# A change to a kernel

A Trainium2 kernel in raw Bass. Each change is traced through the code before it is run; then its result is given, and at the end why.

## The inputs

From the reference program:

~~~python
D_MODEL = 1024
BATCH = 1
SEQ = 128
DEPTH = 1
DEC_BATCH = 1
DEC_SEQ = 512
PAST_LEN = 256
GRID_W = 64
D_CONV = 512
CONV_K = 31
D_MLSTM = 512
N_HEADS = 4
HEAD_DIM = D_MLSTM // N_HEADS
CHUNK = 64
N_GROUPS = 4
EXPERTS_PER_GROUP = 4
N_EXPERTS = N_GROUPS * EXPERTS_PER_GROUP
TOP_K_IN_GROUP = 2
D_EXPERT = 256
N_ADA = 6
EPS = 1e-6
N_IN = 2 * D_CONV + 4 * D_MLSTM + 4 * N_HEADS + 2 * D_MODEL
kernel_name = 'hybrid_conv_mlstm_hmoe_diffusion_step'
_drawn_inputs = setup_inputs
def setup_inputs(seed: int = 0) -> dict:
    key = jax.random.key(seed)
    ks = jax.random.split(key, 32)
    nrm = lambda k, shape, s: jax.random.normal(k, shape, jnp.float32) * s
    D = D_MODEL
    f_bias = jnp.linspace(3.0, 6.0, N_HEADS, dtype=jnp.float32)
    gate_sel = jnp.array([0.0, 1.0], jnp.float32)[None, None, :, None]
    b_gates = nrm(ks[12], (DEPTH, 2, 2, N_HEADS), 0.1) + gate_sel * f_bias
    return {
        'x_prompt': nrm(ks[0], (BATCH, SEQ, D), 1.0),
        'x_sample': nrm(ks[1], (DEC_BATCH, DEC_SEQ, D), 1.0),
        'state_C': nrm(ks[2], (DEC_BATCH, DEPTH, 2, N_HEADS, HEAD_DIM, HEAD_DIM), 0.3),
        'state_n': nrm(ks[3], (DEC_BATCH, DEPTH, 2, N_HEADS, HEAD_DIM), 0.3),
        'state_m': nrm(ks[4], (DEC_BATCH, DEPTH, 2, N_HEADS), 0.5),
        'c': nrm(ks[5], (DEC_BATCH, D), 1.0),
        'c_ctx': nrm(ks[6], (D,), 1.0),
        'norm1_g': 1.0 + nrm(ks[7], (DEPTH, D), 0.05),
        'w_ada': nrm(ks[8], (DEPTH, D, N_ADA * D), 0.5 * D ** -0.5),
        'b_ada': nrm(ks[9], (DEPTH, N_ADA * D), 0.02),
        'w_in': nrm(ks[10], (DEPTH, D, N_IN), D ** -0.5),
        'b_in': nrm(ks[11], (DEPTH, N_IN), 0.02),
        'b_gates': b_gates,
        'w_dw': nrm(ks[13], (DEPTH, CONV_K, D_CONV), CONV_K ** -0.5),
        'b_dw': nrm(ks[14], (DEPTH, D_CONV), 0.02),
        'conv_ln_g': 1.0 + nrm(ks[15], (DEPTH, D_CONV), 0.05),
        'conv_ln_b': nrm(ks[16], (DEPTH, D_CONV), 0.02),
        'w_conv_out': nrm(ks[17], (DEPTH, D_CONV, D), D_CONV ** -0.5),
        'mlstm_hn_g': 1.0 + nrm(ks[18], (DEPTH, D_MLSTM), 0.05),
        'w_mlstm_out': nrm(ks[19], (DEPTH, D_MLSTM, D), D_MLSTM ** -0.5),
        'w_o': nrm(ks[20], (DEPTH, D, D), D ** -0.5),
        'norm2_g': 1.0 + nrm(ks[21], (DEPTH, D), 0.05),
        'w_rg': nrm(ks[22], (DEPTH, D, N_GROUPS), D ** -0.5),
        'b_rg': nrm(ks[23], (DEPTH, N_GROUPS), 0.01),
        'w_re': nrm(ks[24], (DEPTH, D, N_EXPERTS), D ** -0.5),
        'b_re': nrm(ks[25], (DEPTH, N_EXPERTS), 0.01),
        'w_e_gate': nrm(ks[26], (DEPTH, N_EXPERTS, D, D_EXPERT), D ** -0.5),
        'w_e_up': nrm(ks[27], (DEPTH, N_EXPERTS, D, D_EXPERT), D ** -0.5),
        'w_e_down': nrm(ks[28], (DEPTH, N_EXPERTS, D_EXPERT, D), D_EXPERT ** -0.5),
        'norm_final_g': 1.0 + nrm(ks[29], (D,), 0.05),
    }
def setup_inputs(seed=0):
    import zlib
    import numpy as np
    out = dict(_drawn_inputs(seed))
    spreads = {}
    factors = {'state_C': 8.0,
     'state_n': 8.0,
     'state_m': 8.0,
     'b_dw': 8.0,
     'conv_ln_g': 6.649,
     'conv_ln_b': 7.014,
     'mlstm_hn_g': 8.0,
     'norm2_g': 2.88,
     'b_rg': 8.0,
     'b_re': 7.197}
    for name, (base, spread) in spreads.items():
        noise = np.random.default_rng([zlib.crc32(name.encode()), seed]).standard_normal(out[name].shape)
        drawn = base * np.exp(spread * noise) if base else spread * noise
        out[name] = __import__('jax').numpy.asarray(drawn.astype(out[name].dtype))
    for name, factor in factors.items():
        out[name] = (out[name] * factor).astype(out[name].dtype)
    return out
~~~

## The kernel

This version passes the check below. Parts that the changes do not touch are left out, as marked.

~~~python
from contextlib import ExitStack
import concourse.bass as bass
from concourse import mybir
P = 128
D = 1024
KT = D // P
TP, TL = 128, 512
T = TP + TL
NT = T // P
HALF = T // 2
H, HD = 4, 128
DI = H * HD
# ... lines 13 to 21 left out
YW = UW - 2 * PADW
NE, GE, NG = 16, 4, 4
# ... lines 24 to 29 left out
NS = NB + NB % 2
FILL = (NS - NE) // 2
CH = 2048
RING = 4
NGRP, GRP = 4, 32
NRAW_ADA = 8
# ... lines 36 to 42 left out
MUL, ADD, SUB, MAX, MIN = ALU.mult, ALU.add, ALU.subtract, ALU.max, ALU.min
V_CTX, V_C, V_G1, V_BSH, V_BSC, V_BA, V_BGA, V_BQ, V_BK, V_BV, V_BO, V_BMA, V_BMB, V_BDW, V_LG, V_LB, V_HN, NV = (
    0, 8, 16, 24, 32, 40, 44, 48, 52, 56, 60, 64, 72, 80, 84, 88, 92, 96)
C_A, C_GA, C_Q, C_K, C_V, C_O, C_IF = 0, 512, 1024, 1536, 2048, 2560, 3072
# ... lines 47 to 71 left out
UNITS = units()
G0 = len(UNITS)
WCOL = {"a": C_A, "ga": C_GA, "q": C_Q, "k": C_K, "v": C_V, "o": C_O, "gma": C_MA, "gmb": C_MB}
ZKINDS = tuple(WCOL)
def psum_tiles():
    out, by_unit = [], []
    for kind, i in UNITS:
# ... lines 79 to 83 left out
            if kind == "v" and i == 0:
                mine = [("gate", 0)] + mine
# ... lines 86 to 92 stand in the diff
def halved(g):
    return sum(kind != "ada" for kind, _ in UNITS[:g + 1])
# ... lines 95 to 101 stand in the diff
def chunk_order(first):
    return [0, 1, 2, 3, 4] if first == 0 else [0, 4, 3, 2, 1]
def build(nc, a, out):
    top = ExitStack()
    block_stack = ExitStack()
    def sem(name):
        return top.enter_context(nc.semaphore(name))
    def keep(name, shape, dt=F32):
        return top.enter_context(nc.sbuf_tensor(name, shape, dt))
# ... lines 111 to 114 left out
    ident = keep("ident", [P, P])
    identb = keep("identb", [P, P], BF16)
    ones = keep("ones", [P, P])
    onesb = keep("onesb", [P, P], BF16)
    mask = keep("mask", [P, 2, P], BF16)
    vcol = keep("vcol", [P, NV])
    taps = keep("taps", [P, CK * CT])
    cs = keep("cs", [P, KT, GRP])
    pick = keep("pick", [P, GRP])
    modrow = keep("modrow", [P, 256])
    sh1 = keep("sh1", [P, KT, 2])
    sc1 = keep("sc1", [P, KT, 2])
    gbias = keep("gbias", [64, 4])
    m0 = keep("m0", [64, 1])
    rms = keep("rms", [P, 32])
    bqs = keep("bqs", [P, CT])
    lgs = keep("lgs", [P, CT])
    K = 1024
    spans = []
    def place(name, at, shape, dt=F32):
        with ExitStack() as s:
            if at:
                s.enter_context(nc.sbuf_tensor(f"gap_{name}", [P, int(at)], mybir.dt.uint8))
            t = s.enter_context(nc.sbuf_tensor(name, shape, dt))
        return t
    w_h = place("w_h", 138 * K, [P, RING, CH], F32R)
    w_l = place("w_l", 170 * K, [P, RING, CH], F32R)
    w_raw = place("w_raw", 170 * K, [P, RING, CH])
    w_more = place("w_more", 138 * K, [P, RING, CH])
    hh = place("hh", 0, [P, KT, T], F32R)
    hl = place("hl", 20 * K, [P, KT, T], F32R)
    qt = place("qt", 40 * K, [P, H, T])
    kt = place("kt", 50 * K, [P, H, T])
    ktok = place("ktok", 60 * K, [P, H, NT, HD])
    VT0 = 70 * K
    vtok = place("vtok", VT0, [P, H, NT, HD + 1])
    SG0 = 80 * K + 256
    sga = place("sga", SG0, [P, KT, T])
# ... lines 153 to 159 stand in the diff
    pt = place("pt", SM0 + 4352, [P, 2, P])
    kw = place("kw", SM0 + 5376, [P, 2, P])
    st = place("st", SM0 + 6400, [P, T])
    cn = place("cn", SM0 + 8960, [P, 2, HD + 1])
    inter = place("inter", SM0 + 8960 + 1056, [P, HD + 1])
    num = place("num", SM0 + 8960 + 1056 + 544, [P, NT, HD + 1])
    dn = place("dn", SM0 + 8960 + 1056 + 544 + 2592, [P, 3, NT])
    cn0 = place("cn0", SM0 + 13248, [P, 2, HD + 1])
    cout = place("cout", SM0 + 13248 + 1056, [P, HD + 1])
# ... lines 169 to 174 stand in the diff
    lsq = place("lsq", SM0 + 6144, [P, 2, YW])
    hsq = place("hsq", 50 * K, [P, H * NT, HD])
    hrs = place("hrs", SM0 + 12288, [P, 3, H * NT])
    junk = place("junk", SG0, [P, NT, D])
    x5 = place("x5", 40 * K, [P, NT, D])
# ... lines 180 to 184 left out
    xt = place("xt", SG0, [P, KT, T])
    sgt = place("sgt", 40 * K, [P, 2, T])
    at = place("at", 45 * K, [P, 2, T])
    vt = place("vt", SG0, [P, 2, T])
    gz = place("gz", SG0 + 5 * K, [P, 6, T])
# ... lines 190 to 246 left out
    psum = top.enter_context(nc.psum_tensor("psum", [P, 8, 512], F32))
# ... lines 248 to 250 left out
    c_in, lo_early = sem("c_in"), sem("lo_early")
    more_in = [sem(f"more_in{i}") for i in range(RING)]
    state_in = [sem(f"state_in{i}") for i in range(2)]
    raw_in = [sem(f"raw_in{i}") for i in range(RING)]
    consts = sem("consts")
    down_in = [sem(f"down_in{i}") for i in range(2)]
    hi_done = sem("hi_done")
# ... lines 258 to 260 left out
    z_done = sem("z_done")
    z_free = sem("z_free")
    act_step = sem("act_step")
    dve_step = sem("dve_step")
    pe_start, cols_done = sem("pe_start"), sem("cols_done")
    x_ss, x_inv, x_rstd, x_scaled = sem("x_ss"), sem("x_inv"), sem("x_rstd"), sem("x_scaled")
    xt_turned, xt_free = sem("xt_turned"), sem("xt_free")
    zeroed, cs_done, pick_done = sem("zeroed"), sem("cs_done"), sem("pick_done")
    gate_in, wg_hi, wg_lo = sem("gate_in"), sem("wg_hi"), sem("wg_lo")
    tiny_done = sem("tiny_done")
    mod_st = sem("mod_st")
    h_hi, h_lo = sem("h_hi"), sem("h_lo")
    h_mod = sem("h_mod")
    u_done = sem("u_done")
    turn_done, turn_free = sem("turn_done"), sem("turn_free")
# ... lines 276 to 287 left out
        sem(n) for n in ("hn_inv", "hn_rstd", "hn_scaled", "hn_pe", "hmt_done"))
    o_done = sem("o_done")
    conv_step, ln_pe, ln_cent, ln_sq, ln_inv, ln_rstd, ln_norm, ln_y = (
        sem(n) for n in ("conv_step", "ln_pe", "ln_cent", "ln_sq", "ln_inv", "ln_rstd", "ln_norm", "ln_y"))
# ... lines 292 to 301 left out
        sem(n) for n in ("h2_ss", "h2_inv", "h2_rstd", "h2_dve", "h2_pe", "h2_ev", "lg_done"))
# ... lines 303 to 310 left out
        sem(n) for n in ("gu_done", "sil_done", "act_done", "at_done", "a_hi", "a_lo"))
# ... lines 312 to 315 left out
        sem(n) for n in ("f_scaled", "f_both", "f_gated", "f_sum", "f_ss", "f_inv", "f_rstd", "f_out"))
# ... lines 317 to 337 left out
    def head_psum(h):
        at = (6, 4)[h % 2] * 512
# ... lines 340 to 380 left out
    def routing(dve, then):
# ... lines 382 to 399 left out
        then(dve.scalar_tensor_tensor(out=plane(10, GE), in0=plane(9, GE), scalar=NEG, in1=plane(7, GE), op0=MUL, op1=ADD))
# ... lines 401 to 412 left out
        incl, base, blk, place_in = r1[:, 10, 0:NE], r1[:, 10, NE:2 * NE], full(11), full(12)
# ... lines 414 to 420 left out
        then(dve.scalar_tensor_tensor(out=base, in0=base, scalar=float(NE - 1), in1=iota[:, 0:NE], op0=ADD, op1=SUB))
        wide = lambda ap: ap.unsqueeze(1).to_broadcast([P, NT, NE])
        then(dve.tensor_tensor(blk, q, wide(base), ADD))
        then(dve.scalar_tensor_tensor(out=blk, in0=q, scalar=0.0, in1=blk, op0=ALU.is_gt, op1=MUL))
        then(dve.tensor_tensor(blk, blk, wide(iota[:, 0:NE]), ADD))
        then(dve.scalar_tensor_tensor(out=place_in, in0=q, scalar=-float(CAP), in1=pos, op0=MUL, op1=ADD))
        hots2 = r1[:, 13:15, :].rearrange("p i (t e) -> p i t e", t=NT)
        prod = r1[:, 15:17, :].rearrange("p i (t e) -> p i t e", t=NT)
        both = lambda ap: ap.unsqueeze(1).to_broadcast([P, 2, NT, NE])
# ... lines 430 to 440 left out
        for i in range(2):
            ins = dve.tensor_tensor(ob[:, i, :, 1, :], obh[:, i, :, :], over(iota[:, 0:NT], NS), MUL)
# ... lines 443 to 445 left out
        then(dve.scalar_tensor_tensor(out=r1[:, 17, 0:NS], in0=r1[:, 16, NS:2 * NS], scalar=float(P), in1=r1[:, 16, 0:NS],
                                      op0=MUL, op1=ADD))
        dve.tensor_copy(slot_i[:, :], r1[:, 17, 0:NS]).then_inc(slots, 1)
        then(dve.scalar_tensor_tensor(out=pair_of(6), in0=pair_of(2), scalar=float(CAP), in1=pair_of(4), op0=MUL, op1=ADD))
# ... lines 450 to 476 left out
    def experts_pool(pool):
# ... lines 478 to 492 left out
        def body(j, ahead, last=False):
            for s in range(2):
# ... lines 495 to 500 left out
                pool.tensor_tensor(down_l[s][:, 0, :], down_raw[s][:, 0, :], down_h[:, s, :].bitcast(F32),
                                   SUB).then_inc(d_lo, 1)
# ... lines 503 to 514 left out
        for t in range(NT):
            for i, buf in enumerate((ya, yb)):
                pool.indirect_dma_start(out=buf[:, t, :], out_offset=None, in_=y_d,
                                        in_offset=bass.IndirectOffsetOnAxis(ap=row_i[:, t, i:i + 1], axis=0),
                                        bounds_check=NS * CAP - 1).then_inc(yg_in[t], 16)
# ... lines 520 to 525 stand in the diff
        for g in LOAD_ORDER:
            kind, i = UNITS[g]
            src = wsrc(kind, i)
            if RING <= g < NRAW_ADA:
                sp.dma_start(chunk(w_more, g % RING, src.shape[1]), src).then_inc(more_in[g % RING], 16)
                continue
# ... lines 532 to 537 stand in the diff
                             a["x_sample"][0, (n % (NT - 1)) * P:(n % (NT - 1) + 1) * P, :]).then_inc(y_st[n % 2], 16)
            if g >= NRAW_ADA + RING and UNITS[g - RING][0] == "ada":
                ada = UNITS[g - RING][1]
                sp.wait_ge(z_free, TILE_AT["ada", ada] + 1)
                for v in range(2):
                    sp.dma_start(mod_d[NGRP * v:NGRP * (v + 1), (ada - 8) * 256:(ada - 7) * 256],
                                 modrow[v:P:GRP, :]).then_inc(mod_st, 16)
        def gate_up(s, b, pick, first):
            for c, name in enumerate(("w_e_gate", "w_e_up")):
# ... lines 547 to 549 left out
                else:
                    sp.wait_ge(gu_done, b - 1)
                sp.dma_start(chunk(w_raw, slot, KT), pick(a[name], "(p k) n -> p k n")).then_inc(raw_in[slot], 16)
        def down_weights(s, b, pick, first):
            if not first:
                sp.wait_ge(e_used, b - 1)
            sp.dma_start(chunk(down_raw[s], 0, 2), pick(a["w_e_down"], "(k p) n -> p k n")).then_inc(down_in[s], 16)
# ... lines 557 to 592 left out
    def _(pool):
# ... lines 594 to 612 left out
        pool.affine_select(out=mask[:, 1, :], in_=mask[:, 1, :], compare_op=ALU.is_ge, fill=NEG, base=0,
                           pattern=[[-1, P]], channel_multiplier=1).then_inc(consts, 1)
        for g in range(NRAW_ADA, LOW_BY_DVE[0]):
            if g == UNIT_AT["v", 0] - 1:
                pool.wait_ge(h_lo, KT)
                pool.memset(gz[0:64, 5, :], 1.0).then_inc(consts, 1)
                pool.wait_ge(consts, 15)
                pool.memset(gz[0:32, 5, 0:T:P], 0.0).then_inc(consts, 1)
                pool.memset(gz[32:64, 5, P - 1:T:P], 0.0).then_inc(consts, 1)
                pool.wait_ge(consts, 17)
            if UNITS[g][0] == "ada" or g in EARLY_LOW:
                continue
            pool.wait_ge(hi_done, halved(g))
            pool.tensor_tensor(w_l[:, g % RING, :], w_raw[:, g % RING, :], w_h[:, g % RING, :].bitcast(F32),
                               SUB).then_inc(lo_done, 1)
        experts_pool(pool)
    @block.tensor
    def _(pe):
        def turn(dst, src, n=P):
            return pe.transpose(dst, src, ident[0:n, 0:n])
        pe.wait_ge(consts, 2)
        pe.wait_ge(c_in, 32)
        turn(psum[:, 7, 128:144], vrow[0:16, :], 16).then_inc(pe_start, 1)
        pe.wait_ge(cs_done, 1)
        def turn_vectors():
# ... lines 638 to 643 stand in the diff
                n = 2 * t + q
# ... lines 645 to 663 stand in the diff
                pe.wait_ge(h_lo, k + 1)
                for x, (w, r) in enumerate(((wh(k), hh), (wh(k), hl), (wl(k), hh))):
                    for q in range(2):
                        mm = pe.matmul(psum[:, p + q, 0:HALF], w, r[:, k, q * HALF:(q + 1) * HALF],
                                       start=(k == 0 and x == 0), stop=(k == KT - 1 and x == 2))
                if hook:
                    hook(k)
# ... lines 671 to 676 stand in the diff
            if n:
                pe.wait_ge(turn_free, n)
            src = vt[:, h % 2, :] if kind == "v" else kt[:, h, :]
            for t in range(NT):
                mm = turn(flat[:, 4 * 512 + t * P:4 * 512 + (t + 1) * P], src[:, t * P:(t + 1) * P])
            mm.then_inc(turn_done, 1)
        def gates_turn():
            pe.wait_ge(gate_rows, 1)
            pe.wait_ge(turn_free, 2 * H)
# ... lines 686 to 688 left out
            for t in range(NT):
                turn(psum[:, 6, t * 64:(t + 1) * 64], gz[0:64, 3, t * P:(t + 1) * P], 64)
            for ci, (h, d) in enumerate(CHAINS):
                col = 64 + 32 * d + h
                mm = pe.matmul(psum[:, 7, ci * NT:(ci + 1) * NT], ident[64:128, col:col + 1].to_broadcast([64, P]),
                               gz[64:128, 4, (0 if d else P - 1):T:P], start=True, stop=True)
            mm.then_inc(gate_pe, 1)
        def exponents(ci):
# ... lines 697 to 706 stand in the diff
            if ci:
                pe.wait_ge(num_done, NT * ci)
# ... lines 709 to 750 left out
        def channel_sums(n):
            for c in range(CT):
                if n == 0:
                    pe.wait_ge(hmt_done, H)
                    pe.wait_ge(conv_step, CK * CT)
                    src = conv[:, accp(c), 0:YW]
                else:
                    pe.wait_ge(ln_sq, c + 1)
                    src = lsq[:, c % 2, :]
# ... lines 760 to 766 left out
        def low_ready(g):
            if g in LOW_BY_DVE:
                pe.wait_ge(lo_part, LOW_PARTS * (LOW_BY_DVE.index(g) + 1))
            elif g in EARLY_LOW:
                pe.wait_ge(lo_early, EARLY_LOW.index(g) + 1)
            elif g in LATE_LOW:
                pe.wait_ge(lo_late, LATE_LOW.index(g) + 1)
# ... lines 774 to 804 stand in the diff
            if kind == "v" and i == 0:
                pe.wait_ge(wg_lo, 4)
# ... lines 807 to 829 left out
        for half in range(2):
            g = UNIT_AT["wc", half]
            low_ready(g + 1)
            for m in range(4):
                for br in range(2):
# ... lines 835 to 841 left out
                    for k in range(4):
                        if half == 0 and m == 0:
                            pe.wait_ge(b_lo, 4 * br + k + 1)
                        cols = slice(k * 512 + m * P, k * 512 + (m + 1) * P)
# ... lines 846 to 859 left out
        def logits(t):
# ... lines 861 to 864 left out
            for k in range(KT):
                rows = slice(GRP * (k % NGRP), GRP * (k % NGRP + 1))
# ... lines 867 to 930 left out
        def down(s, b, first=False):
# ... lines 932 to 937 left out
            for q in range(2):
                cols = lambda w, j: w[:, j * D + q * 512:j * D + (q + 1) * 512]
# ... lines 940 to 944 left out
        def body(j, first, last):
            for s in range(2):
# ... lines 947 to 956 left out
                split_matmuls(pe, psum[:, s, :], [(xh[:, s, k, :], xl[:, s, k, :], both(wh, k), both(wl, k))
                                                  for k in range(KT)]).then_inc(gu_done, 1)
# ... lines 959 to 964 left out
    def _(act):
        def raw_hi(g):
            raw_landed(act, g)
# ... lines 968 to 974 stand in the diff
            act.dma_start(vrow[row:row + n, :], src.rearrange("(r p) -> r p", p=P)).then_inc(
                c_in if row in (V_CTX, V_C) else vec_in, 16)
        act.dma_start(drow[:, :], a["w_dw"][0].rearrange("k (c p) -> (k c) p", p=P)).then_inc(vec_in, 16)
        act.dma_start(wgr[:, :, :], a["w_in"][0, :, C_IF:C_MA].rearrange("(k p) n -> p k n", p=P)).then_inc(gw_in, 16)
        act.wait_ge(zeroed, 1)
        act.wait_ge(pe_start, 1)
        act.activation(cs[:, :, 0:2], psum[:, 7, 128:144].rearrange("p (v k) -> p k v", v=2), ACT.Silu).then_inc(cs_done, 1)
        for t in range(NT):
            act.wait_ge(x_in[t], 16)
            act.activation(junk[:, t, :], x5[:, t, :], ACT.Square, accum_out=rms[:, t:t + 1]).then_inc(x_ss, 1)
# ... lines 985 to 999 stand in the diff
                    act.activation(wgh[:, :, 64 * f + 32 * d:64 * f + 32 * d + H],
                                   wgr[:, :, 8 * d + 4 * f:8 * d + 4 * f + H], ACT.Copy).then_inc(wg_hi, 1)
        def input_turned(t):
            for q in range(2):
# ... lines 1004 to 1010 stand in the diff
                act.wait_ge(num_done, NT * (ci - 2) + 2)
            act.dma_start(cn0[:, ci % 2, 0:HD], a["state_C"][0, 0, d, h]).then_inc(state_in[ci % 2], 16)
            act.dma_start(cn0[:, ci % 2, HD:HD + 1], a["state_n"][0, 0, d, h].rearrange("(p o) -> p o", o=1)).then_inc(state_in[ci % 2], 16)
        def turned(kind, h):
            n = h if kind == "v" else H + h
            act.wait_ge(turn_done, n + 1)
            src = flat[:, 4 * 512:4 * 512 + T].rearrange("p (t n) -> p t n", t=NT)
            dst = vtok[:, h, :, 0:HD] if kind == "v" else ktok[:, h, :, :]
            act.activation(dst, src, ACT.Copy).then_inc(turn_free, 1)
        def gates():
            act.wait_ge(gate_abs, 1)
            act.activation(gz[0:64, 2, :], gz[0:64, 2, :], ACT.Exp, scale=-1.0).then_inc(act_step, 1)
            act.wait_ge(act_step, 1)
            act.activation(gz[0:64, 2, :], gz[0:64, 2, :], ACT.Ln, bias=1.0).then_inc(gate_ln, 1)
        def gates2():
            act.wait_ge(gate_max, 1)
            for d in range(2):
                act.dma_start(out["new_m"][0, 0, d].rearrange("(h o) -> h o", o=1),
                              mend[32 * d:32 * d + H, :]).then_inc(m_st, 16)
            act.activation(gz[64:128, 4, :], gz[0:64, 1, :], ACT.Exp)
            act.activation(gz[0:64, 3, :], gz[0:64, 3, :], ACT.Exp, scale=-1.0).then_inc(gate_rows, 1)
# ... lines 1032 to 1037 left out
        def high_part(g, part):
            cols = slice(part * (CH // 2), (part + 1) * (CH // 2))
# ... lines 1040 to 1049 left out
        def chain(ci):
# ... lines 1051 to 1053 left out
            def weights(i):
# ... lines 1055 to 1057 left out
                src = psum[:, 4, (c - 1) * P:c * P] if c else psum[:, 5, 0:P]
# ... lines 1059 to 1084 left out
        def evacuate(tile, kind, i):
# ... lines 1086 to 1098 left out
            if (kind, i) == ("gmb", 7):
                act.wait_ge(ln_y, CT)
                act.wait_ge(o_done, H)
                for c in range(CT):
                    act.wait_ge(h_free, c + 1)
                    act.activation(hh[:, c, 0:TP], conv[:, accp(c), 0:TP], ACT.Copy)
                    act.activation(hh[:, c, TP:T].rearrange("p (r w) -> p r w", w=GW), lat(accp(c), U1 - U0), ACT.Copy).then_inc(b_hi, 1)
                for h in range(H):
                    if CT + h < KT - 1:
                        act.wait_ge(h_free, CT + h + 1)
                    else:
                        act.wait_ge(z_done, tile + 1)
                    act.activation(hh[:, CT + h, :], hmt[:, h, :], ACT.Copy).then_inc(b_hi, 1)
            act.wait_ge(z_done, tile + 1)
            bias = lambda base: vcol[:, base + i:base + i + 1]
            def z(dst, func, base, **more):
                act.activation(halves(dst), pair(tile), func, bias=bias(base), **more).then_inc(z_free, 1)
            if kind == "ada":
                if 1 <= tile <= NRAW_ADA:
# ... lines 1118 to 1124 stand in the diff
                z(sgt[:, i % 2, :], ACT.Sigmoid, V_BGA)
            elif kind == "a":
                z(at[:, i % 2, :], ACT.Identity, V_BA)
            elif kind == "gate":
                act.wait_ge(h_lo, KT)
                act.wait_ge(gsum_done, 1)
                act.activation(halves(gz[0:64, 0, :]), pair(tile, slice(0, 64)), ACT.Identity, bias=gsum[:, 0:1])
                act.activation(halves(gz[0:64, 1, :]), pair(tile, slice(64, P)), ACT.Identity,
                               bias=gsum[:, 1:2]).then_inc(z_free, 1)
# ... lines 1134 to 1154 left out
            elif kind == "o":
# ... lines 1156 to 1158 left out
                for h in ((), (0, 1), (2, 3), ())[i]:
                    act.wait_ge(hn_pe, h + 1)
                    act.activation(hmt[:, h, :], head_psum(h), ACT.Copy,
                                   scale=vcol[:, V_HN + h:V_HN + h + 1]).then_inc(hmt_done, 1)
                if i == 3:
                    act.activation(sga[:, :, :], sga[:, :, :], ACT.Sigmoid).then_inc(sga_done, 1)
            elif kind == "gmb":
                act.wait_ge(o_done, H)
# ... lines 1167 to 1173 left out
                if i == 3:
                    act.wait_ge(ln_inv, 1)
                    act.activation(lnr[:, :], lnr[:, :], ACT.Sqrt).then_inc(ln_rstd, 1)
                    for c in range(CT):
                        act.wait_ge(ln_norm, c + 1)
                        act.activation(conv[:, accp(c), 0:YW], conv[:, accp(c), 0:YW], ACT.Silu,
                                       bias=vcol[:, V_LB + c:V_LB + c + 1], scale=vcol[:, V_LG + c:V_LG + c + 1]).then_inc(ln_y, 1)
        for g, (kind, i) in enumerate(UNITS):
            if NRAW_ADA + 2 <= g + 2 < G0 and kind != "wm" and UNITS[g + 2][0] != "ada" and g + 2 not in LOW_BY_DVE:
                raw_hi(g + 2)
            for tile, k, n in TILES_OF[g]:
# ... lines 1185 to 1199 stand in the diff
                act.wait_ge(mrow_done, 1)
                act.dma_start(mod2_d.rearrange("v (p c) -> p v c", p=P), mrow[:, :, :]).then_inc(mod2_st, 16)
                act.wait_ge(mod2_st, 16)
                act.wait_ge(b_lo, 8)
                for j, dst in enumerate((bg1, bsh, bsc)):
# ... lines 1205 to 1208 left out
                act.dma_start(rb[:, 0:NG], a["b_rg"][0:1, :].to_broadcast([P, NG])).then_inc(late_in, 16)
                act.dma_start(rb[:, NG:20], a["b_re"][0:1, :].to_broadcast([P, NE])).then_inc(late_in, 16)
            if kind == "wc":
                for m in range(4 * i, 4 * i + 4):
                    act.wait_ge(m_sum, m + 1)
                    act.activation(mh[:, m, :], mrg[:, m % 2, 0, :], ACT.Copy).then_inc(m_hi, 1)
                if i == 1:
                    act.wait_ge(ab_done, 16)
                    for t in range(NT):
                        src = a["x_prompt"][0] if t == 0 else a["x_sample"][0, (t - 1) * P:t * P, :]
                        act.dma_start(x2[:, t, :], src).then_inc(x2_in, 16)
# ... lines 1220 to 1243 left out
        for n in range(2):
            act.wait_ge(rt_x, n + 1)
            src = rexp[n]
# ... lines 1247 to 1314 left out
    def _(dve):
        steps = [0]
        def then(ins):
            steps[0] += 1
            ins.then_inc(dve_step, 1)
            dve.wait_ge(dve_step, steps[0])
        dve.memset(cs[:, :, :], 0.0).then_inc(zeroed, 1)
        dve.wait_ge(consts, 2)
        dve.tensor_reduce(pick[:, :], ident[:, :].rearrange("p (j v) -> p v j", j=NGRP), AX, ADD).then_inc(pick_done, 1)
# ... lines 1324 to 1332 left out
        for t in range(NT):
            dve.tensor_scalar(x5[:, t, :], x5[:, t, :], rms[:, 8 + t:9 + t], None, MUL).then_inc(x_scaled, 1)
        def early_low(n):
            g = EARLY_LOW[n]
            dve.wait_ge(hi_done, halved(g))
# ... lines 1338 to 1360 stand in the diff
        dve.wait_ge(wg_hi, 4)
        for d in range(2):
            for f in range(2):
                dst = slice(64 * f + 32 * d, 64 * f + 32 * d + H)
                dve.tensor_tensor(wgl[:, :, dst], wgr[:, :, 8 * d + 4 * f:8 * d + 4 * f + H],
                                  wgh[:, :, dst].bitcast(F32), SUB).then_inc(wg_lo, 1)
        def conv_input(c):
            dve.wait_ge(z_free, TILE_AT["a", c] + 1)
            dve.tensor_tensor(conv[:, c, U0:U0 + TP], at[:, c % 2, 0:TP], sgt[:, c % 2, 0:TP], MUL)
            dve.tensor_tensor(lat(c, U1), at[:, c % 2, TP:T].rearrange("p (r w) -> p r w", w=GW),
                              sgt[:, c % 2, TP:T].rearrange("p (r w) -> p r w", w=GW), MUL).then_inc(u_done, 1)
        taken, last_tap, left_psum = [0], [0] * CT, [0] * CT
        acc_psum = flat[:, 6 * 512:6 * 512 + YW]
        def conv_taps(*taps_of):
            for n in range(max(last - first for _, first, last in taps_of)):
                for c, first, last in taps_of:
# ... lines 1377 to 1379 left out
                    src = conv[:, c, k:k + YW]
# ... lines 1381 to 1383 left out
                    if k == 0:
                        if c:
                            dve.wait_ge(conv_step, left_psum[c - 1])
                        ins = dve.tensor_scalar(after, src, w, vcol[:, V_BDW + c:V_BDW + c + 1], MUL, ADD)
                    else:
                        dve.wait_ge(conv_step, last_tap[c])
                        ins = dve.scalar_tensor_tensor(out=after, in0=src, scalar=w, in1=before, op0=MUL, op1=ADD)
# ... lines 1391 to 1407 left out
        dve.wait_ge(z_free, TILE_AT["gate", 0] + 1)
# ... lines 1409 to 1413 left out
        dve.wait_ge(consts, 17)
        then(dve.scalar_tensor_tensor(out=gz[0:64, 1, :], in0=gz[0:64, 1, :], scalar=0.0, in1=gz[0:64, 2, :], op0=MIN,
                                      op1=SUB))
        fwd = lambda n, a0, a1: gz[0:32, n, a0:a1]
        bwd = lambda n, a0, a1: gz[32:64, n, a1 - 1:(a0 - 1 if a0 else None):-1]
        for dirn in (fwd, bwd):
            dve.tensor_tensor_scan(dirn(2, 0, T), dirn(5, 0, T), dirn(1, 0, T), 0.0, MUL, ADD)
            dve.tensor_tensor_scan(dirn(3, 0, TP), dirn(1, 0, TP), dirn(0, 0, TP), 0.0, ADD, MAX)
            start = m0[0:32, :] if dirn is fwd else m0[32:64, :]
            ins = dve.tensor_tensor_scan(dirn(3, TP, T), dirn(1, TP, T), dirn(0, TP, T), start, ADD, MAX)
# ... lines 1424 to 1437 stand in the diff
        turned = flat[:, 4 * 512:4 * 512 + T].rearrange("p (t n) -> p t n", t=NT)
        em = psum[:, 6, 0:NT * 64].rearrange("p (t n) -> p t n", t=NT)
        for d in range(2):
            cols = slice(4 * d, 4 * d + H)
            dve.tensor_copy(tokg[:, 0, :, cols], turned[:, :, 32 * d:32 * d + H])
            dve.tensor_copy(tokg[:, 1, :, cols], turned[:, :, 64 + 32 * d:64 + 32 * d + H])
# ... lines 1444 to 1451 left out
        def weigh(n):
# ... lines 1453 to 1459 left out
            ins = dve.tensor_tensor(pt[:, n % 2, :], st[:, c * P:(c + 1) * P], wt[:, n % 2, :], MUL)
            if i < NT - 1:
                ins = dve.tensor_scalar(kw[:, n % 2, :], ktok[:, h, c, :], wt[:, n % 2, last:last + 1], None, MUL)
            ins.then_inc(p_done, 1)
        def low_part(j, part):
            g = LOW_BY_DVE[j]
            cols = slice(part * (CH // LOW_PARTS), (part + 1) * (CH // LOW_PARTS))
# ... lines 1467 to 1472 left out
        for n in range(NSTEP):
# ... lines 1474 to 1492 left out
            else:
                dve.wait_ge(t_done, (NT - 1) * ci + i)
                ins = dve.tensor_tensor(num[:, c, :], psum[:, 6, 0:HD + 1], inter[:, :], ADD)
                if i < NT - 1:
                    before = cn0[:, ci % 2, :] if i == 1 else cn[:, i % 2, :]
                    ins = dve.scalar_tensor_tensor(out=cn[:, (i + 1) % 2, :], in0=before,
                                                   scalar=decay[:, ci, c:c + 1], in1=upd, op0=MUL, op1=ADD)
                ins.then_inc(num_done, 1)
            if i == NT - 1:
# ... lines 1502 to 1508 left out
                else:
                    for t in range(NT):
                        ins = dve.scalar_tensor_tensor(out=ktok[:, h, t, :], in0=num[:, t, 0:HD], scalar=dn[:, 2, t:t + 1],
# ... lines 1512 to 1535 left out
        two = lambda t: t.rearrange("p (q n) -> p q n", q=2)
# ... lines 1537 to 1592 left out
        def add_mixed(n):
            half, t = n // NT, n % NT
            v, cols = min(t, 1), slice(half * 512, (half + 1) * 512)
# ... lines 1596 to 1598 left out
            ins = dve.tensor_tensor(x2[:, t, cols], x2[:, t, cols], tmp[:, n % 2, :], ADD)
# ... lines 1600 to 1708 left out
~~~

## The check

Each version is built for the chip and then run in the instruction-level simulator with its race detector on. The run must end, and the outputs must be finite and agree with the reference within bounds. A version can fail by a data race, a semaphore race, a deadlock, NaN or inf, wrong values, a read of memory that it has not written, or a refusal by the build. The simulator fills memory that was never written with NaN and refuses most reads of bytes that still belong to an earlier tile.

## Change 1, to the kernel above

~~~diff
--- before.py
+++ after.py
@@ -86,7 +86,9 @@
         by_unit.append([(len(out) + n, *m) for n, m in enumerate(mine)])
         out += mine
     return out, by_unit
-INPUT_AT = {2: (0,), 3: (1, 2), 4: (3, 4)}
+INPUT_AT = {0: (0,), 1: (1, 2), 2: (3, 4)}
+SPLIT_H = {3: 0, 4: 1, 6: 2, 7: 3}
+FIRST = (NRAW_ADA, NRAW_ADA + 1)
 TILES, TILES_OF = psum_tiles()
 TILE_AT = {m: n for n, m in enumerate(TILES)}
 UNIT_AT = {m: n for n, m in enumerate(UNITS)}
@@ -95,7 +97,9 @@
 LOW_BY_DVE = tuple(UNIT_AT["gma", i] + 2 for i in range(4))
 LOW_PARTS = 4
 EARLY_LOW = (NRAW_ADA, NRAW_ADA + 1)
-LOAD_ORDER = (0, 1, 2, 3, 4, 5, 8, 6, 7) + tuple(range(9, G0))
+LOAD_ORDER = (0, 1, 2, 3, 4, 8, 5, 6, 7) + tuple(range(9, G0))
+def bank_of(tile):
+    return 2 * (tile % 2) + (4 if tile in FIRST else 0)
 def loads_of_slot(g):
     return g // RING + (g < RING)
 LATE_LOW = tuple(g for g in range(UNIT_AT["o", 0] + 1, G0) if UNITS[g][0] != "ada")
@@ -153,7 +157,7 @@
     CV0 = 100 * K + 256
     conv = place("conv", CV0, [P, 6, UW + 2])
     SM0 = 119 * K
-    rrow = place("rrow", SM0, [64, T])
+    rsplit = place("rsplit", SM0, [P, T], F32R)
     tokg = place("tokg", SM0 + 2560, [P, 3, NT, 8])
     decay = place("decay", SM0 + 3072, [P, 8, NT])
     wt = place("wt", SM0 + 3328, [P, 2, P])
@@ -169,6 +173,7 @@
     gsum = place("gsum", SM0 + 13248 + 1056 + 544, [64, 2])
     mprev = place("mprev", SM0 + 13248 + 1056 + 576, [64, NT])
     mend = place("mend", SM0 + 13248 + 1056 + 608, [64, 1])
+    stacked = place("stacked", SM0 + 15104, [P, 64], F32R)
     hf = place("hf", 134 * K, [P, NT, HD])
     lnm = place("lnm", SM0, [P, YW])
     lnr = place("lnr", SM0 + 3072, [P, YW])
@@ -520,6 +525,15 @@
     block = top.enter_context(nc.Block())
     @block.sync
     def _(sp):
+        def gate_inputs():
+            sp.wait_ge(consts, 6)
+            for d in range(2):
+                for f in range(2):
+                    rows = slice(32 * d, 32 * d + H)
+                    c = C_IF + 8 * d + 4 * f
+                    sp.dma_start(gbias[rows, 2 * f:2 * f + 1], a["b_in"][0, c:c + H].rearrange("(h o) -> h o", o=1)).then_inc(gate_in, 16)
+                    sp.dma_start(gbias[rows, 2 * f + 1:2 * f + 2], a["b_gates"][0, d, f].rearrange("(h o) -> h o", o=1)).then_inc(gate_in, 16)
+                sp.dma_start(m0[rows, :], a["state_m"][0, 0, d].rearrange("(h o) -> h o", o=1)).then_inc(gate_in, 16)
         for t in range(NT):
             src = a["x_prompt"][0] if t == 0 else a["x_sample"][0, (t - 1) * P:t * P, :]
             sp.dma_start(x5[:, t, :], src).then_inc(x_in[t], 16)
@@ -532,6 +546,8 @@
             if g >= NRAW_ADA:
                 chunk_used(sp, g - (NRAW_ADA if g < NRAW_ADA + RING else RING))
             sp.dma_start(chunk(w_raw, g % RING, src.shape[1]), src).then_inc(raw_in[g % RING], 16)
+            if g == NRAW_ADA + RING - 1:
+                gate_inputs()
             n = g - 2 * NRAW_ADA
             if 0 <= n < NS - NE:
                 sp.dma_start(y_d[(NE + n) * CAP:(NE + n + 1) * CAP, :],
@@ -638,6 +654,7 @@
             pe.wait_ge(vec_in, VEC_IN)
             turn(psum[:, 6, 128:128 + NV], vrow[:, :], NV)
             turn(psum[:, 6, 256:256 + CK * CT], drow[:, :], CK * CT).then_inc(pe_start, 1)
+            pe.wait_ge(pick_done, 1)
         def turn_input(t):
             pe.wait_ge(x_scaled, t + 1)
             for q in range(2):
@@ -645,19 +662,19 @@
                 if n >= 2:
                     pe.wait_ge(xt_free, n - 1)
                 for k in range(4):
-                    mm = turn(psum[:, 1 + 2 * (n % 2), k * P:(k + 1) * P], x5[:, t, (4 * q + k) * P:(4 * q + k + 1) * P])
+                    mm = turn(psum[:, 1 + n % 2, k * P:(k + 1) * P], x5[:, t, (4 * q + k) * P:(4 * q + k + 1) * P])
                 mm.then_inc(xt_turned, 1)
         def tiny(g):
             pe.wait_ge(z_free, g + 1)
             for j in range(2):
-                at = 4 * (g % 2) + 2 * j
-                mm = pe.matmul(psum[:, 4 + g // 2, at:at + 2], modrow[:, j * P:(j + 1) * P], pick[:, 0:2],
+                at = 4 * g + 2 * j
+                mm = pe.matmul(psum[:, 3, at:at + 2], modrow[:, j * P:(j + 1) * P], pick[:, 0:2],
                                start=True, stop=True)
             mm.then_inc(tiny_done, 1)
         def open_tile(tile):
-            if tile >= 2:
+            if tile >= 2 and tile - 2 not in FIRST:
                 pe.wait_ge(z_free, tile - 1)
-            return 2 * (tile % 2)
+            return bank_of(tile)
         def gemm(tile, wh, wl, hook=None):
             p = open_tile(tile)
             for k in range(KT):
@@ -671,6 +688,34 @@
                 if tile == len(TILES) - 1 and k < KT - 1:
                     mm.then_inc(h_free, 1)
             mm.then_inc(z_done, 1)
+        def first_high(k):
+            pe.wait_ge(h_lo, k + 1)
+            pe.wait_ge(hi_done, halved(NRAW_ADA))
+            for j, tile in enumerate(FIRST):
+                w = w_h[:, NRAW_ADA % RING, k * 256 + j * P:k * 256 + (j + 1) * P]
+                for r in (hh, hl):
+                    for q in range(2):
+                        pe.matmul(psum[:, bank_of(tile) + q, 0:HALF], w, r[:, k, q * HALF:(q + 1) * HALF],
+                                  start=(k == 0 and r is hh), stop=False)
+        def first_low(j, k):
+            w = w_l[:, NRAW_ADA % RING, k * 256 + j * P:k * 256 + (j + 1) * P]
+            for q in range(2):
+                mm = pe.matmul(psum[:, bank_of(FIRST[j]) + q, 0:HALF], w, hh[:, k, q * HALF:(q + 1) * HALF],
+                               start=False, stop=(k == KT - 1))
+            return mm
+        def first_tiles():
+            for k in range(3, KT - 2):
+                first_high(k)
+            pe.wait_ge(lo_early, 1)
+            for k in range(KT - 2):
+                for j in range(2):
+                    first_low(j, k)
+            for k in range(KT - 2, KT):
+                first_high(k)
+            for j in range(2):
+                for k in range(KT - 2, KT):
+                    mm = first_low(j, k)
+                mm.then_inc(z_done, 1)
         def turn_tokens(kind, h):
             pe.wait_ge(z_free, TILE_AT[kind, h] + 1)
             n = h if kind == "v" else H + h
@@ -697,10 +742,10 @@
             h, d = CHAINS[ci]
             if ci:
                 pe.wait_ge(w_done, NT * ci)
-            row = ident[0:64, 32 * d + h:32 * d + h + 1].to_broadcast([64, P])
-            pe.matmul(psum[:, 4, :], row, rrow[:, P:T], start=True, stop=False)
+            row = stacked[:, 32 * d + h:32 * d + h + 1].to_broadcast([P, P])
+            pe.matmul(psum[:, 4, :], row, rsplit[:, P:T], start=True, stop=False)
             pe.matmul(psum[:, 4, :], identb[:, :], mask[:, d:d + 1, :].to_broadcast([P, 4, P]), start=False, stop=True)
-            pe.matmul(psum[:, 5, 0:P], row, rrow[:, 0:P], start=True, stop=False)
+            pe.matmul(psum[:, 5, 0:P], row, rsplit[:, 0:P], start=True, stop=False)
             pe.matmul(psum[:, 5, 0:P], identb[:, :], mask[:, d, :], start=False, stop=True).then_inc(r_done, 1)
         def scores(ci):
             h, _ = CHAINS[ci]
@@ -774,31 +819,36 @@
             else:
                 pe.wait_ge(lo_done, halved(g) - len(EARLY_LOW))
         STEP_AT = (2, 3, 5, 6)
+        turn_vectors()
         for g, (kind, i) in enumerate(UNITS):
             if kind in ("wc", "wm", "wo"):
                 continue
             if kind == "ada":
                 tile = TILE_AT[kind, i]
-                p = open_tile(tile)
+                p, at = open_tile(tile), 0
+                if g < NRAW_ADA:
+                    p, at = 0, 256 * (g % 2)
                 raw_landed(pe, g)
                 raw = w_more if RING <= g < NRAW_ADA else w_raw
                 for k in range(KT):
                     rows = slice(GRP * (k % NGRP), GRP * (k % NGRP + 1))
-                    mm = pe.matmul(psum[rows, p, 0:256], cs[:, k, :], raw[:, g % RING, k * 256:(k + 1) * 256],
+                    mm = pe.matmul(psum[rows, p, at:at + 256], cs[:, k, :], raw[:, g % RING, k * 256:(k + 1) * 256],
                                    start=(k < NGRP), stop=(k >= KT - NGRP))
                 mm.then_inc(z_done, 1)
                 if g >= NRAW_ADA:
                     continue
-                if g == 0:
-                    turn_vectors()
-                    pe.wait_ge(pick_done, 1)
-                else:
-                    tiny(g - 1)
                 for t in INPUT_AT.get(g, ()):
                     turn_input(t)
+                if g >= NRAW_ADA - 2:
+                    first_high(2 * (g - NRAW_ADA + 2))
+                tiny(g)
+                if g == NRAW_ADA - 2:
+                    first_high(1)
                 if g == NRAW_ADA - 1:
-                    tiny(g)
                     pe.wait_ge(xt_free, 2 * NT)
+                continue
+            if g == NRAW_ADA:
+                first_tiles()
                 continue
             low_ready(g)
             hi, lo = w_h[:, g % RING, :], w_l[:, g % RING, :]
@@ -968,7 +1018,7 @@
             if g < NRAW_ADA + RING:
                 chunk_used(act, g - RING)
             act.activation(w_h[:, g % RING, :], w_raw[:, g % RING, :], ACT.Copy).then_inc(hi_done, 1)
-        pair = lambda tile, rows=slice(0, P): psum[rows, 2 * (tile % 2):2 * (tile % 2) + 2, 0:HALF]
+        pair = lambda tile, rows=slice(0, P): psum[rows, bank_of(tile):bank_of(tile) + 2, 0:HALF]
         halves = lambda ap: ap.rearrange("p (q n) -> p q n", q=2)
         for row, src in VROWS:
             n = src.shape[0] // P
@@ -985,15 +1035,7 @@
         act.wait_ge(cols_done, 1)
         act.wait_ge(x_inv, 1)
         act.activation(rms[:, 8:8 + NT], rms[:, 8:8 + NT], ACT.Sqrt).then_inc(x_rstd, 1)
-        def gate_inputs():
-            act.wait_ge(consts, 6)
-            for d in range(2):
-                for f in range(2):
-                    rows = slice(32 * d, 32 * d + H)
-                    c = C_IF + 8 * d + 4 * f
-                    act.dma_start(gbias[rows, 2 * f:2 * f + 1], a["b_in"][0, c:c + H].rearrange("(h o) -> h o", o=1)).then_inc(gate_in, 16)
-                    act.dma_start(gbias[rows, 2 * f + 1:2 * f + 2], a["b_gates"][0, d, f].rearrange("(h o) -> h o", o=1)).then_inc(gate_in, 16)
-                act.dma_start(m0[rows, :], a["state_m"][0, 0, d].rearrange("(h o) -> h o", o=1)).then_inc(gate_in, 16)
+        def gate_weights():
             act.wait_ge(gw_in, 16)
             for d in range(2):
                 for f in range(2):
@@ -1004,7 +1046,7 @@
                 n = 2 * t + q
                 act.wait_ge(xt_turned, n + 1)
                 act.activation(xt[:, 4 * q:4 * q + 4, t * P:(t + 1) * P],
-                               psum[:, 1 + 2 * (n % 2), :].rearrange("p (k n) -> p k n", k=4), ACT.Copy).then_inc(xt_free, 1)
+                               psum[:, 1 + n % 2, :].rearrange("p (k n) -> p k n", k=4), ACT.Copy).then_inc(xt_free, 1)
         def load_state(ci):
             h, d = CHAINS[ci]
             if ci >= 2:
@@ -1118,7 +1160,10 @@
                     act.wait_ge(tiny_done, tile)
                 if i > NRAW_ADA:
                     act.wait_ge(mod_st, 32 * (i - NRAW_ADA))
-                act.activation(modrow[:, :], psum[:, 2 * (tile % 2), 0:256], ACT.Copy).then_inc(z_free, 1)
+                src = psum[:, bank_of(tile), 0:256]
+                if tile < NRAW_ADA:
+                    src = psum[:, 0, 256 * (tile % 2):256 * (tile % 2 + 1)]
+                act.activation(modrow[:, :], src, ACT.Copy).then_inc(z_free, 1)
             elif kind == "ga":
                 if i >= 2:
                     act.wait_ge(u_done, i - 1)
@@ -1185,15 +1230,15 @@
                 evacuate(tile, k, n)
             for t in INPUT_AT.get(g, ()):
                 input_turned(t)
-            if g == NRAW_ADA - 2:
+            if g == NRAW_ADA - 3:
                 raw_hi(EARLY_LOW[0])
-            if NRAW_ADA // 2 <= g < NRAW_ADA:
-                for k in range(2 * g - NRAW_ADA, 2 * g - NRAW_ADA + 2):
+            if g in SPLIT_H:
+                for k in range(2 * SPLIT_H[g], 2 * SPLIT_H[g] + 2):
                     act.wait_ge(h_mod, k + 1)
                     act.activation(hh[:, k, :], xt[:, k, :], ACT.Copy).then_inc(h_hi, 1)
             if g == NRAW_ADA - 1:
                 raw_hi(EARLY_LOW[1])
-                gate_inputs()
+                gate_weights()
             if kind == "wc":
                 raw_hi(g + 3)
             if (kind, i) == ("wc", 0):
@@ -1338,23 +1383,24 @@
             dve.tensor_tensor(w_l[:, g % RING, :], w_raw[:, g % RING, :], w_h[:, g % RING, :].bitcast(F32),
                               SUB).then_inc(lo_early, 1)
         dve.wait_ge(xt_free, 2 * NT)
-        for k in range(KT):
-            if k == KT - 2:
+        for i in range(KT // 2):
+            if i == 3:
                 early_low(0)
-            if k % 2 == 0:
-                i, ks = k // 2, slice(k, k + 2)
-                dve.wait_ge(tiny_done, 2 * i + 2)
-                vec = lambda base: vcol[:, base + k:base + k + 2].unsqueeze(2).to_broadcast([P, 2, 2])
-                mods = psum[:, 4 + i, 0:8].rearrange("p (m k v) -> p m k v", m=2, k=2)
-                dve.tensor_tensor(sh1[:, ks, :], mods[:, 0, :, :], vec(V_BSH), ADD)
-                then(dve.tensor_tensor(sc1[:, ks, :], mods[:, 1, :, :], vec(V_BSC), ADD))
-                then(dve.scalar_tensor_tensor(out=sc1[:, ks, :], in0=sc1[:, ks, :], scalar=1.0, in1=vec(V_G1),
-                                              op0=ADD, op1=MUL))
-            for v, cols in ((0, slice(0, TP)), (1, slice(TP, T))):
-                ins = dve.tensor_scalar(xt[:, k, cols], xt[:, k, cols], sc1[:, k, v:v + 1], sh1[:, k, v:v + 1], MUL, ADD)
-            ins.then_inc(h_mod, 1)
-            dve.wait_ge(h_hi, k + 1)
-            dve.tensor_tensor(hl[:, k, :], xt[:, k, :], hh[:, k, :].bitcast(F32), SUB).then_inc(h_lo, 1)
+            ks = slice(2 * i, 2 * i + 2)
+            dve.wait_ge(tiny_done, 2 * i + 2)
+            vec = lambda base: vcol[:, base + 2 * i:base + 2 * i + 2].unsqueeze(2).to_broadcast([P, 2, 2])
+            mods = psum[:, 3, 8 * i:8 * i + 8].rearrange("p (m k v) -> p m k v", m=2, k=2)
+            dve.tensor_tensor(sh1[:, ks, :], mods[:, 0, :, :], vec(V_BSH), ADD)
+            then(dve.tensor_tensor(sc1[:, ks, :], mods[:, 1, :, :], vec(V_BSC), ADD))
+            then(dve.scalar_tensor_tensor(out=sc1[:, ks, :], in0=sc1[:, ks, :], scalar=1.0, in1=vec(V_G1),
+                                          op0=ADD, op1=MUL))
+            for k in range(2 * i, 2 * i + 2):
+                for v, cols in ((0, slice(0, TP)), (1, slice(TP, T))):
+                    ins = dve.tensor_scalar(xt[:, k, cols], xt[:, k, cols], sc1[:, k, v:v + 1], sh1[:, k, v:v + 1], MUL, ADD)
+                ins.then_inc(h_mod, 1)
+            for k in range(2 * i, 2 * i + 2):
+                dve.wait_ge(h_hi, k + 1)
+                dve.tensor_tensor(hl[:, k, :], xt[:, k, :], hh[:, k, :].bitcast(F32), SUB).then_inc(h_lo, 1)
         early_low(1)
         dve.wait_ge(gate_in, GATE_IN)
         dve.tensor_tensor(gsum[:, :], gbias[:, 0:4:2], gbias[:, 1:4:2], ADD).then_inc(gsum_done, 1)
@@ -1424,14 +1470,17 @@
         then(ins)
         dve.tensor_tensor(gz[0:64, 4, :], gz[0:64, 0, :], gz[0:64, 2, :], SUB)
         dve.memset(mprev[:, :], 0.0)
-        then(dve.tensor_tensor(rrow[:, :], gz[0:64, 2, :], gz[0:64, 3, :], SUB))
+        dve.tensor_tensor(stacked[:, :], ident[:, 0:64], ident[:, 64:P], ADD)
+        then(dve.tensor_tensor(gz[0:64, 5, :], gz[0:64, 2, :], gz[0:64, 3, :], SUB))
+        then(dve.tensor_copy(rsplit[0:64, :], gz[0:64, 5, :]))
+        dve.tensor_tensor(rsplit[64:P, :], gz[0:64, 5, :], rsplit[0:64, :].bitcast(F32), SUB)
         dve.tensor_copy(mprev[0:32, 1:2], m0[0:32, :])
         dve.tensor_copy(mprev[32:64, NT - 1:NT], m0[32:64, :])
         dve.tensor_copy(mprev[0:32, 2:NT], gz[0:32, 3, 2 * P - 1:T - P:P])
         dve.tensor_copy(mprev[32:64, 1:NT - 1], gz[32:64, 3, 2 * P:T:P])
         dve.tensor_copy(mend[0:32, :], gz[0:32, 3, P - 1:P])
         then(dve.tensor_copy(mend[32:64, :], gz[32:64, 3, 0:1]))
-        dve.tensor_tensor(gz[0:64, 1, :].rearrange("p (t n) -> p t n", t=NT), rrow[:, :].rearrange("p (t n) -> p t n", t=NT),
+        dve.tensor_tensor(gz[0:64, 1, :].rearrange("p (t n) -> p t n", t=NT), gz[0:64, 5, :].rearrange("p (t n) -> p t n", t=NT),
                           mprev[:, :].unsqueeze(2).to_broadcast([64, NT, P]), ADD).then_inc(gate_max, 1)
         conv_taps((3, 0, PSUM_TAPS[3]))
         dve.wait_ge(gate_pe, 1)
~~~

### Trace

1. Hunks in order.
 - Tables: `INPUT_AT` moves to units 0, 1, 2. `SPLIT_H`, `FIRST=(8,9)` and `bank_of` are new. `LOAD_ORDER` puts unit 8 before 5.
 - SBUF: `rrow [64,T]` becomes `rsplit [P,T]` F32R at SM0, and `stacked` is added at SM0+15104.
 - SP: `gate_inputs` moves here, after the load of unit 11.
 - PE: `pick_done` wait moved; input turns go to banks 1 and 2, `tiny` to bank 3; `open_tile` skips a wait; `first_high`, `first_low`, `first_tiles` are new; `exponents` takes K=128 F32R operands; the ada loop puts tiles in halves of bank 0.
 - ACT: `pair`, the modrow source, the `raw_hi(8)` point and the h split units change.
 - DVE: the modulation loop goes in pairs, and the row goes through `gz[0:64,5]` into `rsplit`.

2. Loads. Unit 8 goes to `w_raw` slot 0 after `chunk_used(sp, 0)`, which needs only PE's unit 0. Units 5, 6, 7 follow into `w_more`. PE's unit 0 needs load 0, the vectors and `cs_done`, none of them behind load 8. Slot 0 counts come out as 1 for unit 0, 2 for unit 8 and 3 for unit 12, matching `g // RING + (g < RING)`. No cycle.

3. Bank 0 halves. Can PE write tile 1 at columns 256:512 while ACT reads tile 0 at 0:256? `open_tile(1)` has no wait. `tiny(0)` runs first on PE, however, with `pe.wait_ge(z_free, 1)`, and ACT raises `z_free` on the modrow copy. The same holds at g=3 (`z_free` 4) and g=7 (8). The `start` matmuls clear only written-bits of data already read. This closes by `pe.wait_ge(z_free, g + 1)`.

4. Input turns. n=0 and 1 use banks 1 and 2; n=2 reuses bank 1 after `xt_free` 1; n=9 uses bank 2 after `xt_free` 8, so n=7 has left. ACT consumes all ten at g=0, 1, 2, matching PE. `x_scaled` depends on ACT instructions before the unit loop.

5. Waits around `first_high`, by hand.
 - DVE i=0 needs `xt_free` 10 and `tiny_done` 2. It posts `h_mod` 1 and 2 before waiting on `h_hi`; ACT answers at g=3.
 - DVE i=1 needs `tiny_done` 4; ACT answers at g=4.
 - ACT at g=5 evacuates tile 5, then does `raw_hi(8)`, needing chunk 4 used, which is already done. `hi_done` is then 1.
 - PE at g=6 does its ada group first, then `first_high(0)` (`h_lo` 1, `hi_done` 1), `tiny(6)` and `first_high(1)`. ACT's tile 6 evacuation needs `tiny_done` 6, given at g=5.
 - DVE i=2 needs `tiny_done` 6 and the ACT split at g=6. PE at g=7 needs only `h_lo` 3, then `tiny(7)` gives 8.
 - DVE at i=3 does `early_low(0)` (`hi_done` 1) before waiting for 8. ACT splits 6 and 7 at g=7.
 No cycle.

6. Accumulation in FIRST. `bank_of(8)=4` and `bank_of(9)=6`, so banks 4 to 7 each hold one group. The high part is issued for k=0, 1, 2, 3, 4, 5; then low 0 to 5 after `lo_early` 1; then high 6, 7 and low 6, 7. All 8 k get three products. `start` is only on k=0 with `hh`, and the stop lands on low k=7. `z_done` rises once per tile, to 9 and 10. Bank 6 formerly held vector columns: DVE's `h_lo` follows the `cols_done` chain through ACT, so those reads are over.

7. Reuse after FIRST. Tile 10 takes banks 0 and 1 without a wait: `tiny(7)` covers tile 7 and `xt_free` 10 covers bank 1. Tile 11 takes banks 2 and 3: `first_high(7)` waited for `h_lo` 8, after every DVE read of bank 3. Tile 12 waits `z_free` 11. Banks 6 and 7 are also the conv accumulator, and `conv_input` waits for an `a` tile. The `units()` body is left out, though `ga` must come before `a`, since `conv_input` waits on the `a` tile alone. `turn_tokens` waits for later tiles.

8. Bank 3 of the tiny products. DVE reads `psum[:, 3, 8*i:8*i+8]` while PE later writes columns 4g. Is DVE's i=0 read ordered before `tiny(3)`? `tiny(3)` waits only `z_free` 4, posted by ACT before its `h_mod` wait. So nothing orders them; formerly each pair had its own bank. Bytes are disjoint: i=0 reads 0:8 and `tiny(3)` writes 12:16. The Trainium skill's PSUM page says two engines in one bank and quadrant at the same time collide even at different addresses. Do they meet in time? `tiny(2)` follows the last turn directly, while DVE waits for ACT to copy that turn's 512 columns. `tiny(3)` follows a 1 MiB load for unit 3 and an evacuation. The i=1 read follows `tiny(3)`, while `tiny(4)` needs another ada group, evacuation and usually load. Before `tiny(6)` stands `first_high(0)`. Overlap is unlikely but not excluded by a semaphore.

9. SBUF. `stacked` takes 256 bytes at SM0+15104, ending at SM0+15360 = 134K, where `hf` begins. `mend` ends at SM0+14916. `rsplit` is 2560 bytes and ends where `tokg` starts; partitions 64:128 were already inside that column range.

10. Row arithmetic. `gz[0:64,5]` held the scan multiplier; its readers are earlier DVE scans, closed by `then(ins)`. The copy to `rsplit[0:64]` is waited on, and the subtraction's inputs both start at partition 0, with its output at 64. `stacked[p,c]` is 1 for p=c and p=c+64, so the matmul adds high and low parts, each times an exact 1. Shapes agree: K=128, N=512 into bank 4 and N=128 into bank 5. `rsplit` low precedes `gate_max` on DVE behind a later `then`; ACT waits `gate_max`, posts `gate_rows`, and `gates_turn` waits for it. The broadcast column worked in fp32; an F32R broadcast is new, and the printed lines do not contradict it.

11. Gate inputs. SP waits `consts` 6, then issues ten DMAs after load 11, whose own wait is chunk 3. DVE's `gate_in` wait comes after `early_low(1)`, and nothing SP needs up to load 11 waits on that. `gate_weights` keeps the `gw_in` wait.

12. Weighing. Ordering, counts, accumulation and space close. The riskiest access is DVE's read of bank 3 beside later `tiny` writes: disjoint columns, complete before the read by `dve.wait_ge(tiny_done, 2 * i + 2)`, with separation from later writes only in time. A detector that demands order per bank would report a data race there; otherwise a pass is expected.

Verdict before the run: it passes the check (chance of passing: 70 in 100).

### Result

The version failed with a data race.

~~~text
PsumBankConflict: PSUM bank conflict (core 0): DVE READ(psum) and the earlier PE WRITE(psum) both use PSUM bank 3, partitions 0-31, and nothing orders them: the earlier instruction is PE instruction #73 and engine DVE is only synchronized with PE instructions through #71.
Prior Instruction I-732 :  PE Matmult out=[dt.float32@psum_set+1546:[[4096, 128], [1, 2]]] in=[dt.float32@pick_set:[[32, 128], [1, 2]], dt.float32@modrow_set+128:[[256, 128], [1, 128]]] start_tensor_calc=True stop_tensor_calc=True tile_size=(128, 128) tile_position=(0, 0)  update:S[tiny_done]++1
Current Instruction I-5990 : DVE TensorTensor wait:S[tiny_done]>=2 out=[dt.float32@sh1_set:[[16, 128], [1, 4]]] in=[dt.float32@psum_set+1536:[[4096, 128], [1, 4]], dt.float32@vcol_set+24:[[96, 128], [1, 2], [0, 2]]] op=AluOpType.add 
~~~

## Trying a fix

Step 8 found it. `psum_set+1546` is bank 3, column 10: PE #73 ends `tiny(2)`. DVE's `i=0` read at 1536 holds `tiny_done` 2, reaching only #71. Each pair needs a bank free of other live accesses; extra waits would delay the early tiles' chain.

~~~diff
--- before.py
+++ after.py
@@ -90,4 +90,5 @@
 SPLIT_H = {3: 0, 4: 1, 6: 2, 7: 3}
 FIRST = (NRAW_ADA, NRAW_ADA + 1)
+TINY_BANK = (4, 3, 1, 2)
 TILES, TILES_OF = psum_tiles()
 TILE_AT = {m: n for n, m in enumerate(TILES)}
@@ -668,6 +669,6 @@
             pe.wait_ge(z_free, g + 1)
             for j in range(2):
-                at = 4 * g + 2 * j
-                mm = pe.matmul(psum[:, 3, at:at + 2], modrow[:, j * P:(j + 1) * P], pick[:, 0:2],
+                at = 4 * (g % 2) + 2 * j
+                mm = pe.matmul(psum[:, TINY_BANK[g // 2], at:at + 2], modrow[:, j * P:(j + 1) * P], pick[:, 0:2],
                                start=True, stop=True)
             mm.then_inc(tiny_done, 1)
@@ -1390,5 +1391,5 @@
             dve.wait_ge(tiny_done, 2 * i + 2)
             vec = lambda base: vcol[:, base + 2 * i:base + 2 * i + 2].unsqueeze(2).to_broadcast([P, 2, 2])
-            mods = psum[:, 3, 8 * i:8 * i + 8].rearrange("p (m k v) -> p m k v", m=2, k=2)
+            mods = psum[:, TINY_BANK[i], 0:8].rearrange("p (m k v) -> p m k v", m=2, k=2)
             dve.tensor_tensor(sh1[:, ks, :], mods[:, 0, :, :], vec(V_BSH), ADD)
             then(dve.tensor_tensor(sc1[:, ks, :], mods[:, 1, :, :], vec(V_BSC), ADD))
~~~

Bank 4's read precedes `h_lo` 1, hence `first_high(0)`. Before tile 11, bank 3 holds only `tiny(2)` and `tiny(3)`. Banks 1 and 2 are entered after `z_free` 5 and 7, behind ACT's copies of all turns, and left before `h_lo` 8, hence tiles 10 and 11. No count or size changes. A second fault may still hide in banks 6 and 7 against likely vector reads or the conv accumulator, or in the F32R row. Chance of passing: 80 in 100.

The patched version failed with a data race.

~~~text
RaceCondition: Single-core race (core 0)
WRITE(wgh) without proper synchronization with prior op WRITE(wgh) which is Pool instruction #10, but this WRITE is only synchronized with Pool instructions through #7.
Prior Instruction I-406 :  PL Memset out=[dt.float32@wgh_set:[[1024, 128], [1, 1024]]] mode=Const constant=0  update:S[consts]++1
Current Instruction I-5027 : ACT Activation wait:S[gw_in]>=16 out=[dt.float32r@wgh_set:[[1024, 128], [128, 8], [1, 4]]] in=[dt.float32@wgr_set:[[128, 128], [16, 8], [1, 4]], 0, 1, 0] func=ActivationFunctionType.Copy  update:S[wg_hi]++1
~~~

### A second try, on top of the first

The bank 3 conflict is no longer reported; the run stops at another fault, one the first hid. Pool instruction #10, I-406, memsets all of `wgh` and raises `consts`. ACT's I-5027, the first copy in `gate_weights`, waits only for `gw_in` 16, which covers the DMA into `wgr`; ACT is synchronized with Pool only through #7. Change 1 set it off: `act.wait_ge(consts, 6)` stood at the head of ACT's `gate_inputs`, ahead of both its DMAs and the `wgh` copies. The wait moved to SP with the DMAs, and the copies kept none. A repair must order the memset before the copies. Restoring the wait in `gate_weights` does so where it stood before, and DVE's `wgl` writes inherit it through `wg_hi` 4. SP keeps its own wait for `gbias` and `m0`.

~~~diff
--- before.py
+++ after.py
@@ -1038,4 +1038,5 @@
         act.activation(rms[:, 8:8 + NT], rms[:, 8:8 + NT], ACT.Sqrt).then_inc(x_rstd, 1)
         def gate_weights():
+            act.wait_ge(consts, 6)
             act.wait_ge(gw_in, 16)
             for d in range(2):
~~~

The same threshold ordered these copies in the passing kernel, so it should cover #10. Pool likely raises `consts` to 6 in its setup, before its loop, so the wait adds no cycle, and no count or byte changes. What remains open lies later: the F32R row broadcast, the write to `rsplit[64:P]`, banks 6 and 7 beside the conv accumulator, and likely left-out users of the moved tiles. Chance of passing: 80 in 100.

The patched version passed the check.

The last run passed with both edits in place; the patched version was not run on a chip. The `wgh` wait was added alone between two runs, the bank edit was too. Both faults are cured, but the products no longer share one bank. The Pool lines that raise `consts` are left out, so that a count of 6 covers the memset rests on the runs and not on printed code. The first cause says "holds `tiny_done` 2, reaching only #71": `tiny_done` 2 reaches #47, the end of `tiny(1)`. DVE's `xt_free` wait reaches #71.

## Why change 1 failed

The rule is in the Trainium skill's PSUM page: two engines in one bank and quadrant need ordering even at disjoint addresses. Before the change, `psum[:, 4 + g // 2, ...]` gave each pair its own bank, so waiting for the pair covered every product written there. By that page a real overlap on the chip raises `PSUM_COLLISION` and can corrupt the read. Whether these two meet in time was not run.

The second rule: a wait moved to another engine stops ordering what stays behind, unless another chain of semaphores still does.

The trace in hindsight. Step 8 found the place, the rule and the missing order ("So nothing orders them"), then let estimated timing and disjoint columns decide. Step 12 cited `dve.wait_ge(tiny_done, 2 * i + 2)`, which orders only earlier products, and said itself that only time separates the later writes, yet it still counted ordering as closed.

Step 8 also dismissed `tiny(2)` because it "follows the last turn directly". DVE's knowledge of PE ends at that turn, so `tiny(2)` is the first unordered write, as the printed order of `turn_input(t)` and `tiny(g)` shows.

Step 11 noted that `gate_weights` keeps the `gw_in` wait but did not list `act.wait_ge(consts, 6)`, which left ACT with `gate_inputs`. The second run reported the race on `wgh` that this wait had prevented, and the patched version, with the wait restored, passed.

To carry over. When PSUM results that had separate banks are packed into one, check every later write to that bank against every other engine's read in the same quadrant by semaphores alone; disjoint columns and expected timing do not order them. When a wait moves to another engine with some of its lines, check what the lines left behind still needed from it.
